# A change to a kernel

A Trainium2 kernel in raw Bass. Each change is traced through the code before it is run; then its result is given, and at the end why.

## The inputs

From the reference program:

~~~python
D_MODEL = 1024
BATCH = 1
SEQ = 256
DEPTH = 1
MLA_HEADS = 8
MLA_NOPE = 64
MLA_ROPE = 32
MLA_QK = MLA_NOPE + MLA_ROPE
MLA_V = 64
MLA_W = MLA_HEADS * MLA_V
MLA_Q_RANK = 256
MLA_KV_RANK = 128
ROPE_THETA = 10000.0
Q_BLOCK = 128
RWKV_HEADS = 8
RWKV_N = 64
RWKV_W = RWKV_HEADS * RWKV_N
DECAY_LORA = 64
AAA_LORA = 64
GATE_LORA = 128
MIX_W = MLA_W + RWKV_W
MLA_IN = MLA_Q_RANK + MLA_KV_RANK + MLA_ROPE
RWKV_IN = 3 * RWKV_W + DECAY_LORA + AAA_LORA + GATE_LORA
IN_W = MLA_IN + RWKV_IN
N_GROUPS = 4
EXPERTS_PER_GROUP = 8
N_EXPERTS = N_GROUPS * EXPERTS_PER_GROUP
TOP_K = 2
D_EXPERT = 256
NORM_EPS = 1e-6
LNX_EPS = 64e-5
DEPTH_2 = 2
D_PLE = 256
D_POOL = 512
D_CONV = D_MODEL - D_POOL
POOL_WINDOWS = (2, 4, 8, 16)
N_POOL_GROUPS = len(POOL_WINDOWS)
POOL_GROUP_DIM = D_POOL // N_POOL_GROUPS
CONV_WIDTH = 31
D_IN_PROJ = D_POOL + 2 * D_CONV
D_FF_DENSE = 2816
N_EXPERTS_2 = 8
D_FF_EXPERT = 3584
N_DENSE = (DEPTH_2 + 1) // 2
N_MOE = DEPTH_2 // 2
LN_EPS = 1e-5
def setup_inputs(seed=0):
    out = dict(first_inputs(seed))
    for name, value in second_inputs(seed + 1).items():
        if name != "x":
            out[name + "_2"] = value
    return out
def setup_inputs(seed=0):
    import zlib
    import numpy as np
    out = dict(_drawn_inputs(seed))
    spreads = {}
    factors = {'g_cq': 39.512,
     'rw_k_k': 44.671,
     'rw_k_a': 3.895,
     'rw_lnx_g': 7.944,
     'rw_lnx_b': 34.814,
     'b_group': 39.959,
     'b_expert': 22.173,
     'pool_scale_2': 5.848,
     'conv_b_2': 6.229,
     'conv_ln_g_2': 21.887,
     'conv_ln_b_2': 24.998,
     'g_kn': 16.512,
     'g_ckv': 3.293,
     'g_qn': 3.153,
     'g_mla_out': 6.902,
     'g_ffn': 4.526}
    for name, (base, spread) in spreads.items():
        noise = np.random.default_rng([zlib.crc32(name.encode()), seed]).standard_normal(out[name].shape)
        drawn = base * np.exp(spread * noise) if base else spread * noise
        out[name] = __import__('jax').numpy.asarray(drawn.astype(out[name].dtype))
    for name, factor in factors.items():
        out[name] = (out[name] * factor).astype(out[name].dtype)
    return out
~~~

## The kernel

This version passes the check below. Parts that the changes do not touch are left out, as marked.

~~~python
from contextlib import ExitStack
import numpy as np
import concourse.bass as bass
from concourse import mybir
F32 = mybir.dt.float32
I32 = mybir.dt.int32
U32 = mybir.dt.uint32
ALU = mybir.AluOpType
ACT = mybir.ActivationFunctionType
AX_X = mybir.AxisListType.X
RMAX = bass.bass_isa.ReduceOp.max
P = 128
D = 1024
S = 256
# ... lines 15 to 17 left out
H, NOPE, ROPE, VD = 8, 64, 32, 64
QK = NOPE + ROPE
HALF = ROPE // 2
# ... lines 21 to 70 left out
STEPS = {
# ... lines 72 to 96 left out
    "dve_front": [
# ... lines 98 to 105 left out
        "mixT 1", "x1 0", "x1 1",
# ... lines 107 to 116 left out
    "block2_pe": [
        "xT mix 0 0", "xT mix 0 1", "xT mix 0 2", "xT mix 0 3", "taps 0", "conv in 0 0", "conv in 0 1", "conv in 0 2",
        "conv 3 0", "conv sum 0", "pool 0", "conv squares 0", "mix 0", "xT ffn 0 0", "xT ffn 0 1", "xT ffn 0 2",
        "xT ffn 0 3", "up 0", "hT 0 0", "hT 0 1", "up 1", "hT 1 0", "hT 1 1", "up 2", "hT 2 0", "hT 2 1", "up 3",
# ... lines 121 to 123 left out
        "xT ffn 1 0", "xT ffn 1 1", "xT ffn 1 2", "xT ffn 1 3", "logits", "places", "pT 1", "ple 1", "xT ple 1 0",
        "xT ple 1 1", "ple gate 1 0 0", "xT ple 1 2", "xT ple 1 3", "ple gate 1 0 1", "ple gate 1 1 0", "ple gate 1 1 1",
    ],
    "block2_act": [
        "xT mix 0 0", "xT mix 0 1", "xT mix 0 2", "xT mix 0 3", "gate 0 0", "gate 0 1", "gate 0 2",
        "gate 0 3", "pool in 0", "conv 3 0", "squares 0", "conv std 0", "silu 0", "conv out 0", "ln1 std 0 0",
        "ln1 std 0 1", "xT ffn 0 0", "xT ffn 0 1", "xT ffn 0 2", "xT ffn 0 3", "silu 0 0", "silu 0 1", "silu 1 0",
# ... lines 131 to 134 left out
        "ln1 std 1 0", "ln1 std 1 1", "xT ffn 1 0", "xT ffn 1 1", "xT ffn 1 2", "xT ffn 1 3", "x kept 0", "x kept 1",
# ... lines 136 to 138 left out
    "block2_dve": [
        "pads 0", "taps 0", "conv in 0 0", "conv in 0 1", "conv in 0 2", "conv in 0 3", "conv 0", "pooled 0",
        "centred 0", "pool out 0", "conv var 0", "conv normed 0", "ln1 var 0 0", "ln1 0 0", "ln1 var 0 1", "ln1 0 1", "hidden 0 0",
        "hT 0 0", "hidden 0 1", "hT 0 1", "hidden 1 0", "hT 1 0", "hidden 1 1", "hT 1 1", "hidden 2 0", "hT 2 0",
        "hidden 2 1", "hT 2 1", "hidden 3 0", "hT 3 0", "hidden 3 1", "hT 3 1", "hidden 4 0", "hT 4 0", "hidden 4 1",
        "hT 4 1", "hidden 5 0", "hT 5 0", "hidden 5 1", "hT 5 1", "ffn 0", "ln2 var 0 0", "ln2 0 0", "ln2 var 0 1",
        "ln2 0 1", "x 0 0", "x 0 1", "pads 1", "taps 1", "conv in 1 0", "conv in 1 1", "conv in 1 2", "conv in 1 3",
        "conv 1", "pooled 1", "centred 1", "pool out 1", "conv var 1", "conv normed 1", "ln1 var 1 0", "ln1 1 0", "ln1 var 1 1",
        "ln1 1 1", "diffs", "mask", "over", "ln2 var 1 0", "ln2 1 0", "ln2 var 1 1", "ln2 1 1", "x 1 0 0",
# ... lines 148 to 150 left out
def build(nc, x, positions, g_mix, w_in, g_cq, w_uq, g_ckv, w_uk, w_uv, g_qn, g_kn, g_mla_out, rw_mu, rw_w0, rw_w2,
# ... lines 152 to 155 left out
    with ExitStack() as ctx:
# ... lines 157 to 163 left out
        x_sb = sb("x_sb", [P, TT, D])
        xn = sb("xn", [P, TT, D])
        xT = sb("xT", [P, KD, S])
# ... lines 167 to 170 left out
        before = sb("before", [P, P])
# ... lines 172 to 183 left out
        ps = ctx.enter_context(nc.psum_tensor("ps", [P, 8, 512], F32))
# ... lines 185 to 272 left out
        pool_step, act_step, dve_step = sem("pool_step"), sem("act_step"), sem("dve_step")
        consts = steps("consts")
        pe_f, act_f, dve_f = steps("pe_front"), steps("act_front"), steps("dve_front")
# ... lines 276 to 305 left out
        key, rank_e, rank_of, rev8, cap_of, count_of = (rt(E2) for _ in range(6))
# ... lines 307 to 351 left out
        used = sem("used")
# ... lines 353 to 376 left out
        def columns_of(bank, f):
            return ps[:, bank:bank + (f + 511) // 512, :].rearrange("p b n -> p (b n)")[:, 0:f]
# ... lines 379 to 423 left out
        def _(sp):
            for t in range(TT):
                sp.dma_start(x_sb[:, t, :], x[0, t * P:(t + 1) * P, :]).then_inc(ld_x, 16)
# ... lines 427 to 572 left out
            for t in range(TT):
                for n in range(2):
                    half = slice(n * 512, (n + 1) * 512)
                    sp.wait_ge(*bl["dve"](f"x 1 {t} {n}"))
                    sp.dma_start(out[0, t * P:(t + 1) * P, half], x_sb[:, t, half]).then_inc(out_written, 16)
            sp.wait_ge(out_written, 16 * 2 * TT)
        @block.gpsimd
        def _(pool):
# ... lines 581 to 597 left out
            link(pool.affine_select(out=before[:, :], in_=ones[:, :], compare_op=ALU.is_gt, fill=0.0, base=0,
# ... lines 599 to 651 left out
            pool.wait_ge(*dve_f("x1 1"))
# ... lines 653 to 661 left out
        def _(act):
# ... lines 663 to 669 left out
            for t in range(TT):
                act.wait_ge(ld_x, 16 * TT)
                act_f.raise_by(act.activation(xn[:, t, :], x_sb[:, t, :], ACT.Square, accum_out=ss_x[:, t:t + 1]), f"x squares {t}")
# ... lines 673 to 808 left out
            for t in range(TT):
                act.wait_ge(*dve_f("x1 1"))
                m1a.raise_by(act.activation(xn[:, t, :], x_sb[:, t, :], ACT.Square, accum_out=ss_x[:, t:t + 1]), f"squares {t}")
# ... lines 812 to 835 left out
            def mixer_act(l):
# ... lines 837 to 862 left out
                for t in range(TT):
                    act.wait_ge(*bd(f"ln1 var {l} {t}"))
                    ba.raise_by(act.activation(rstd[:, t:t + 1], rstd[:, t:t + 1], ACT.Sqrt), f"ln1 std {l} {t}")
# ... lines 866 to 893 left out
            turned_x(0, "ffn 0")
# ... lines 895 to 902 left out
            turned_x(1, "ffn 1")
            for t in range(TT):
                ba.raise_by(act.activation(xn[:, t, :], x_sb[:, t, :], ACT.Copy), f"x kept {t}")
# ... lines 906 to 969 left out
        def _(pe):
# ... lines 971 to 1132 left out
            def per_head(t, bank, left, right, **kw):
                for h in range(2 * J):
                    for c in range(2):
                        half = slice(N * c, N * c + N)
                        ins = mm(ps[half, bank, h * N:(h + 1) * N], left(half, h), right(half, h), **kw)
# ... lines 1138 to 1180 left out
                pe_f.raise_by(per_head(t, 2 + 4 * t, lambda p_, h: invT[p_, t, h, :], lambda p_, h: akv[p_, t, h, :], start=True,
                                       stop=True), f"u0 {t}")
                for c in range(2):
                    half = slice(N * c, N * c + N)
                    for h in range(2 * J):
                        par, j = h // J, h % J
                        ins = mm(ps[N * par:N * par + N, 4 * t + c, j * N:(j + 1) * N], kk_t[half, t, natural(h)], invT[half, t, h, :],
                                 start=True, stop=True)
                pe_f.raise_by(ins, f"w {t}")
            for c in range(NCH):
                t, half = c // 2, slice(N * (c % 2), N * (c % 2) + N)
                tok = slice(c * N, c * N + N)
                if c > 0:
                    pe.wait_ge(*act_f(f"w {t}" if c > 1 else "w 1"))
                    pe.wait_ge(*dve_f(f"state {c - 1}"))
                    for h in range(2 * J):
                        par, j = h // J, h % J
                        rows_h = slice(N * par, N * par + N)
                        ins = mm(ps[half, par, j * N:(j + 1) * N], w_sb[rows_h, t, c % 2, j, :], st[rows_h, j, :], start=True, stop=True)
                    pe_f.raise_by(ins, f"w s {c}")
                    if c == 3:
                        pe.wait_ge(*dve_f("y 1"))
                    for h in range(2 * J):
                        par, j = h // J, h % J
                        rows_h = slice(N * par, N * par + N)
                        ins = mm(ps[half, 4 + par, j * N:(j + 1) * N], rt_f[rows_h, j, tok], st[rows_h, j, :], start=True, stop=True)
                    pe_f.raise_by(ins, f"r s {c}")
                pe.wait_ge(*dve_f(f"u {c}"))
                if c < NCH - 1:
                    if c == 0:
                        pe.wait_ge(*act_f("g"))
                    for h in range(2 * J):
                        par, j = h // J, h % J
                        ins = mm(ps[N * par:N * par + N, 3, j * N:(j + 1) * N], b_t[half, t, natural(h)], u_t[half, t, h, :], start=True,
                                 stop=True)
                    pe_f.raise_by(ins, f"state {c}")
                if c == 0:
                    pe.wait_ge(*dve_f("u0"))
                if c >= 2:
                    pe.wait_ge(*dve_f(f"y {c - 2}"))
                for h in range(2 * J):
                    par, j = h // J, h % J
                    o = ps[half, 6, h * N:(h + 1) * N]
                    mm(o, gram[half, t, 1, par, j * N:(j + 1) * N], u_t[half, t, h, :], start=True, stop=False)
                    ins = mm(o, gram[half, t, 1, par, (J + j) * N:(J + j + 1) * N], v_t[half, t, natural(h)], start=False,
                             stop=True)
                pe_f.raise_by(ins, f"y {c}")
            pe.wait_ge(ld_wob, 16)
            for t in range(TT):
                pe.wait_ge(*dve_f(f"y gated {t}"))
                for j in range(J):
                    ins = turn_(ps[:, 7, j * P:(j + 1) * P], y_t[:, t, j * P:(j + 1) * P], ident[:, :])
                pe_f.raise_by(ins, f"yT {t}")
                pe.wait_ge(*dve_f(f"mixT {t}"))
                for n in range(2):
                    for k in range(4):
                        ins = mm(ps[:, 2 * t + n, :], mixT[:, 4 + k, t * P:(t + 1) * P], w_o_b[:, k, n * 512:(n + 1) * 512],
                                 start=(k == 0), stop=(k == 3))
                pe_f.raise_by(ins, f"w_o {t}")
            m1a, m1d, m1p = m1["act"], m1["dve"], m1["pe"]
            ba, bd, bp = bl["act"], bl["dve"], bl["pe"]
            def turn_tile(src, stage, name, t, waits):
                for w in waits:
                    pe.wait_ge(*w)
                for g in range(2):
                    for k in range(4):
                        ins = turn_(ps[:, 2 * t + g, k * P:(k + 1) * P], by_chunk(src[:, t, :])[:, 4 * g + k, :], ident[:, :])
                    stage.raise_by(ins, f"{name} {2 * t + g}")
            def turn_x(src, stage, name, waits):
                for t in range(TT):
                    turn_tile(src, stage, name, t, waits(t))
            def logits(experts, w, at):
                for t in range(TT):
                    for k in range(KD):
                        ins = mm(ps[:, 4 + t, at:at + experts], xT[:, k, t * P:(t + 1) * P], w[:, k, :], start=(k == 0),
                                 stop=(k == KD - 1))
                return ins
            def places(stage, n):
                mm(ps[:, 6, 0:n], before[:, :], mask[:, 0, 0:n], start=True, stop=True)
                mm(ps[:, 6, n:2 * n], ones[:, :], mask[:, 0, 0:n], start=True, stop=False)
# ... lines 1261 to 1273 stand in the diff
                    for t in range(TT):
                        ins = mm(ps[:, k // 4, (k % 4) * P:(k % 4 + 1) * P], by_chunk(xn[:, t, :])[:, k, :], ga_sel[:, t, :],
                                 start=(t == 0), stop=(t == TT - 1))
                ins.then_inc(q_gath, 1)
                for t in range(TT):
                    ins = turn_(ps[:, 3, 256 + t * P:256 + (t + 1) * P], sc_sel[:, t, :], ident[:, :])
                ins.then_inc(q_turn, 1)
                pe.wait_ge(q_xg, it + 1)
                for n in range(2):
                    for j in range(4):
                        pe.wait_ge(piece1[half_place(4 * n + j)], (it + 1) * 16)
                    for k in range(KD):
                        for j in range(4):
                            at = half_place(4 * n + j) * HALFP
                            ins = mm(ps[32 * j:32 * j + 32, 2, n * F1:(n + 1) * F1], xg[:, k, 32 * j:32 * j + 32],
                                     ring[:, at + k * F1:at + (k + 1) * F1], start=(k == 0), stop=(k == KD - 1),
                                     tile_position=(0, 32 * j))
                    ins.then_inc(used1, 4)
                pe.wait_ge(q_hid, it + 1)
                for c in range(2):
                    ins = turn_(ps[:, 3, c * P:(c + 1) * P], hh[:, 0, 0:F1].rearrange("p (q c) -> p c q", c=2)[:, c, :], ident[:, :])
                ins.then_inc(q_hT, 1)
                pe.wait_ge(q_hTs, it + 1)
                for j in range(4):
                    pe.wait_ge(piece1[half_place(8 + j)], (it + 1) * 16)
                for n in range(2):
                    for c in range(2):
                        for j in range(4):
                            at = half_place(8 + j) * HALFP + c * D + n * 512
                            ins = mm(ps[32 * j:32 * j + 32, 4 + n, :], hT[:, c, 32 * j:32 * j + 32], ring[:, at:at + 512],
                                     start=(c == 0), stop=(c == 1), tile_position=(0, 32 * j))
                ins.then_inc(used1, 4)
                pe.wait_ge(q_yg, it + 1)
                pe.wait_ge(q_scT, it + 1)
                for t in range(TT):
                    if t == 1:
                        pe.wait_ge(q_add, 2 * it + 2)
                    for n in range(2):
                        ins = mm(ps[:, 6 + n, :], sc_T[:, t, :], yg[:, n * 512:(n + 1) * 512], start=True, stop=True)
                    ins.then_inc(q_scat, 1)
            with pe.Fori(0, NQ) as q:
                quad_pe(q)
            extra = pe.value_load(over_i[0:1, 0:1], min_val=0, max_val=S // CAP1 - 1)
            with pe.If(extra > 0):
                with pe.Fori(1, extra + 1) as r:
                    with pe.Fori(0, NQ) as q:
                        quad_pe(r * NQ + q)
                pe.drain().then_inc(more_done1, 1)
            def has(n):
                pe.wait_ge(landed[(n + 1) % PLACES], 16 * (n // PLACES + 1))
            def mixer_pe(l, n0):
                turn_x(x_sb, bp, f"xT mix {l}", lambda t: [m1d("done") if l == 0 else bd(f"x 0 {t}")])
                if l == 0:
                    pe.wait_ge(ld_conv, 16)
                ins = turn_(ps[:, 6, 0:CW * NPC], conv_rows[0:CW * NPC, l, :], ident[0:CW * NPC, 0:CW * NPC])
                for r in range(4):
                    for g in range(4):
                        ins = mm(ps[TILE * r:TILE * (r + 1), 6, P + 16 * g:P + 16 * (g + 1)],
                                 conv_rows[0:CW * NPC, l, TILE * g:TILE * (g + 1)],
                                 ident[0:CW * NPC, :].rearrange("q (i m) -> q i m", m=16)[:, :, 4 * r + 2:4 * r + 4],
                                 start=True, stop=True, tile_position=(0, TILE * r))
                bp.raise_by(ins, f"taps {l}")
                has(n0)
                has(n0 + 1)
                pe.wait_ge(*ba(f"xT mix {l} 3"))
                def project(n, i, bank, half):
                    w = chunked(place(n0 + n), 512)
                    for k in range(KD):
                        ins = mm(ps[:, bank, half * S:(half + 1) * S], w[:, k, i * P:(i + 1) * P], xT[:, k, :], start=(k == 0),
                                 stop=(k == KD - 1))
                    return ins
                for i in range(NPC):
                    project(0, i, i, 0)
                    ins = project(1, i, i, 1)
                    if i < NPC - 1:
                        bp.raise_by(ins, f"conv in {l} {i}")
                    else:
                        ins.then_inc(used, 2)
                has(n0 + 2)
                for i in range(NPC):
# ... lines 1354 to 1407 left out
            def last_ple_pe():
# ... lines 1409 to 1428 left out
                turn_tile(x_sb, bp, "xT ple 1", 0, [bd("ln2 1 0")])
# ... lines 1430 to 1432 left out
                turn_tile(x_sb, bp, "xT ple 1", 1, [bd("ln2 1 1")])
# ... lines 1434 to 1436 left out
                gate(1, 1)
            def ple_pe(l, n0):
                pe.wait_ge(ld_p, 16 * TT * (l + 1))
                pe.wait_ge(*bd(f"ffn {l}"))
                for k in range(2):
                    for t in range(TT):
                        ins = turn_(ps[:, 0, k * S + t * P:k * S + (t + 1) * P], p_sb[t][:, k * P:(k + 1) * P], ident[:, :])
                bp.raise_by(ins, f"pT {l}")
                has(n0)
                wp = place(n0)[:, 0:2 * D].rearrange("p (k n) -> p k n", k=2)
                pe.wait_ge(*ba(f"pT {l}"))
                for t in range(TT):
                    for n in range(2):
                        for k in range(2):
                            ins = mm(ps[:, 4 + 2 * t + n, :], pT[:, k, t * P:(t + 1) * P], wp[:, k, n * 512:(n + 1) * 512],
                                     start=(k == 0), stop=(k == 1))
                ins.then_inc(used, 1)
                has(n0 + 1)
                has(n0 + 2)
                wg = [place(n0 + 1 + a).rearrange("p (k n) -> p k n", k=4) for a in range(2)]
                for t in range(TT):
                    turn_tile(x_sb, bp, f"xT ple {l}", t, [bd(f"ln2 {l} {t}")])
                    pe.wait_ge(*ba(f"xT ple {l} {2 * t + 1}"))
                    for n in range(2):
                        for k in range(KD):
                            ins = mm(ps[:, 2 * t + n, :], xT[:, k, t * P:(t + 1) * P], wg[k // 4][:, k % 4, n * 512:(n + 1) * 512],
                                     start=(k == 0), stop=(k == KD - 1))
                    if t == 0:
                        bp.raise_by(ins, f"ple gate {l} {t}")
                    else:
                        ins.then_inc(used, 2)
            mixer_pe(0, MIX0)
            turn_x(x_sb, bp, "xT ffn 0", lambda t: [bd(f"ln1 0 {t}")])
            pe.wait_ge(*ba("xT ffn 0 3"))
            def dense_down(u, t):
                n_c = UD[u] // P
                n2 = DENSE0 + DENSE.index(("w2", u))
                if t == 0:
                    has(n2)
                pe.wait_ge(*bd(f"hT {u} {t}"))
                w = place(n2)[:, 0:n_c * D].rearrange("p (c n) -> p c n", c=n_c)
                for n in range(2):
                    for c in range(n_c):
                        ins = mm(ps[:, 4 + 2 * t + n, :], hT[:, c, :], w[:, c, n * 512:(n + 1) * 512], start=(u == 0 and c == 0),
                                 stop=(u == len(UD) - 1 and c == n_c - 1))
                if t == 1:
                    ins.then_inc(used, 1)
            def dense_turn(u, t):
                n_c = UD[u] // P
                pe.wait_ge(*bd(f"hidden {u} {t}"))
                v = hh[:, t, 0:UD[u]].rearrange("p (c q) -> p c q", c=n_c)
                for c in range(n_c):
                    ins = turn_(ps[:, 3, c * P:(c + 1) * P], v[:, c, :], ident[:, :])
                bp.raise_by(ins, f"hT {u} {t}")
            before_ = None
            for u in range(len(UD)):
                n1, n3 = DENSE0 + DENSE.index(("w1", u)), DENSE0 + DENSE.index(("w3", u))
                has(n1)
                has(n3)
                for t in range(TT):
                    if u > 0:
                        pe.wait_ge(*ba(f"silu {u - 1} {t}"))
                    for k in range(KD):
                        ins = mm(ps[:, t, 0:UD[u]], xT[:, k, t * P:(t + 1) * P], chunked(place(n1), UD[u])[:, k, :],
                                 start=(k == 0), stop=(k == KD - 1))
                    if t == 1:
                        ins.then_inc(used, 1)
                    if before_:
                        dense_turn(*before_)
                    for k in range(KD):
                        ins = mm(ps[:, 2, 0:UD[u]], xT[:, k, t * P:(t + 1) * P], chunked(place(n3), UD[u])[:, k, :],
                                 start=(k == 0), stop=(k == KD - 1))
                    if t == 0:
                        bp.raise_by(ins, f"up {u}")
                    else:
                        ins.then_inc(used, 1)
                    if before_:
                        dense_down(*before_)
                    before_ = (u, t)
            dense_turn(*before_)
# ... lines 1517 to 1527 stand in the diff
                for i in range(4):
                    for t in range(TT):
                        ins = mm(ps[:, (7, 3)[step], i * P:(i + 1) * P], by_chunk(xn[:, t, :])[:, 4 * step + i, :], p_ga[:, t, 0, :],
                                 start=(t == 0), stop=(t == TT - 1))
                ins.then_inc(p_gath, 1)
            def gather_narrow():
                pe.wait_ge(p_sel, 2)
                pe.wait_ge(p_xg, 1)
                n = WIDTHS[0][1]
                for k in range(KD):
                    for t in range(TT):
                        ins = mm(ps[:, 7, k * n:(k + 1) * n], by_chunk(xn[:, t, :])[:, k, :], p_ga[:, t, 1, 0:n],
                                 start=(t == 0), stop=(t == TT - 1))
                ins.then_inc(p_gath, 1)
            def gather_both(p, step):
                if step == 0:
                    pe.wait_ge(p_sel, 2 * p + 2)
                    pe.wait_ge(p_scT, 2 * p)
                w0, w1 = WIDTHS[p]
                n = w0 + w1
                for i in range(2):
                    to = ps[:, (7, 3, 0, 1)[step], i * n:(i + 1) * n]
                    for t in range(TT):
                        if w0 == P:
                            of = p_ga[:, t, :, :].rearrange("p m s -> p (m s)")[:, 0:n]
                        else:
                            of, to = p_ga[:, t, :, 0:w1], ps[:, (7, 3, 0, 1)[step], i * n:(i + 1) * n].rearrange("p (m s) -> p m s", m=2)
                        ins = mm(to, by_chunk(xn[:, t, :])[:, 2 * step + i, :], of, start=(t == 0), stop=(t == TT - 1))
                ins.then_inc(p_gath, 1)
            def pair_scatter(p, step):
                if step == 0:
                    pe.wait_ge(p_scT, 2 * p)
                    pe.wait_ge(p_yg_s, 2 * p)
                pe.wait_ge(p_add, 4 * (p - 1) + step + 1)
                t, n = step // 2, step % 2
                mm(ps[:, 7, :], p_scT2[:, 0, t, :], p_yg[:, n * 512:(n + 1) * 512], start=True, stop=False)
                if WIDTHS[p - 1][1] == SMALL:
                    half = slice(SMALL * n, SMALL * (n + 1))
                    ins = mm(ps[:, 7, :], p_scT2[half, 1, t, :], p_yn[half, 0:512], start=False, stop=True)
                else:
                    ins = mm(ps[:, 7, :], p_scT2[:, 1, t, :], p_yn[:, n * 512:(n + 1) * 512], start=False, stop=True)
                ins.then_inc(p_scat, 1)
            def last_scatter(t):
                if t == 0:
                    pe.wait_ge(p_scT, 2 * (PAIRS - 1) + 4)
                    pe.wait_ge(p_yg_s, 2 * (PAIRS - 1) + 3)
                for n, y in enumerate((p_yg, p_yn)):
                    if (t, n) == (0, 1):
                        pe.wait_ge(p_y_last, 1)
                    ins = mm(ps[:, 2 * t + n, :], p_scT2[:, n, t, :], y[:, 0:512], start=True, stop=True)
                ins.then_inc(p_scat, 1)
            def pair_pe(p):
                widths, last = WIDTHS[p], p == PAIRS - 1
                x_p = pair_x(widths)
                def slots_k(m, k):
                    return x_p[:, k, 0:widths[0]] if m == 0 else x_p[:, k, widths[0]:]
                def has_piece(m, what, u, a):
                    n = MOE0 + p * len(PAIR) + PAIR.index((m, what, u, a))
                    has(n)
                    return place(n)
                def rows_of(m, what, u, a):
                    f = PARTS[u][1]
                    rows_k = PLACE // f
                    w = has_piece(m, what, u, a).rearrange("p (k f) -> p k f", f=f)
                    n, up_side = widths[m], int(what == "w3")
                    parts = P // n
                    bank = (2, 1)[m] * up_side
                    for i in range(rows_k):
                        k = rows_k * a + i
                        start, stop = k == 0, k == KD - 1
                        if parts == 1:
                            for b in range(f // 512):
                                ins = mm(ps[:, bank + b, :], slots_k(m, k), w[:, i, b * 512:(b + 1) * 512], start=start, stop=stop)
                            continue
                        for j in range(parts):
                            c = f // parts
                            columns = w[:, i, c * j:c * (j + 1)]
                            if c == P:
                                columns = w[:, i, :].rearrange("p (j q c) -> p j c q", j=2, c=2)[:, j // 2, j % 2, :]
                            ins = mm(ps[n * j:n * (j + 1), bank, 0:c], slots_k(m, k), columns, start=start, stop=stop,
# ... lines 1608 to 1707 left out
            def expert_pe(e):
# ... lines 1709 to 1714 left out
                def rows_of(what, u, bank):
                    w = chunked(has_piece(what, u), 512)
                    for k in range(KD):
                        ins = mm(ps[:, bank, :], xg[:, k, :], w[:, k, :], start=(k == 0), stop=(k == KD - 1))
# ... lines 1719 to 1769 left out
        def _(dve):
# ... lines 1771 to 1784 left out
            for t in range(TT):
                mark(dve_f, ts(by_chunk(xn[:, t, :]), eighths(x_sb[:, t, :]), rs_x[:, t:t + 1], None, ALU.mult), f"xn {t}")
# ... lines 1787 to 1827 left out
            for t in range(TT):
# ... lines 1829 to 1845 left out
                x1, x2 = qk[:, t, :, NOPE:NOPE + HALF], qk[:, t, :, NOPE + HALF:]
                prod = [rope_t[:, n, :].rearrange("p (h d) -> p h d", h=2 * H) for n in range(4)]
                sin, cos = spread(trig[:, 0, t, :], 1, 2 * H), spread(trig[:, 1, t, :], 1, 2 * H)
                link(tt(prod[0], x1, cos, ALU.mult))
                link(tt(prod[1], x2, sin, ALU.mult))
                link(tt(prod[2], x2, cos, ALU.mult))
                link(tt(prod[3], x1, sin, ALU.mult))
                link(tt(x1, prod[0], prod[1], ALU.subtract))
# ... lines 1854 to 1919 left out
            for t in range(TT):
                dve.wait_ge(*pe_f(f"w_o mla {t}"))
                x_t = x_sb[:, t, :].rearrange("p (b n) -> p b n", b=2)
# ... lines 1923 to 1982 left out
            def centre(t):
                y_h, mean_h, _ = heads_of(t)
# ... lines 1985 to 1987 left out
            def variance(t):
                _, _, var_h = heads_of(t)
# ... lines 1990 to 1992 left out
            def gated(t):
                y_h, _, var_h = heads_of(t)
# ... lines 1995 to 2027 left out
            for t in range(TT):
                dve.wait_ge(*pe_f(f"w_o {t}"))
                x_t = x_sb[:, t, :].rearrange("p (b n) -> p b n", b=2)
                mark(dve_f, tt(x_t, x_t, ps[:, 2 * t:2 * t + 2, :], ALU.add), f"x1 {t}")
# ... lines 2032 to 2057 left out
            for t in range(TT):
                mark(m1d, ts(by_chunk(xn[:, t, :]), eighths(x_sb[:, t, :]), rs_x[:, t:t + 1], None, ALU.mult), f"xn {t}")
# ... lines 2060 to 2089 left out
            def quad_dve(q, it, shifted=None):
# ... lines 2091 to 2107 left out
                for t in range(TT):
                    dve.wait_ge(q_scat, it * 2 + (t + 1))
                    x_t = x_sb[:, t, :].rearrange("p (b n) -> p b n", b=2)
# ... lines 2111 to 2125 left out
            def layer_norm(l, which, gain, bias, t):
                x_t = x_sb[:, t, :]
                for b in range(2):
                    link(dve.bn_stats(stats[:, t, b, :], x_sb[:, t, b * 512:(b + 1) * 512]))
# ... lines 2130 to 2137 left out
            def mixer_dve(l):
# ... lines 2139 to 2184 left out
                for t in range(TT):
                    dve.wait_ge(*(bp(f"mix {l}") if t == 0 else read((MIX0, MIX1)[l] + 5)))
                    b = 4 + 2 * t
                    x_t = x_sb[:, t, :].rearrange("p (b n) -> p b n", b=2)
                    link(stt(x_t, x_t, ALPHA, ps[:, b:b + 2, :], ALU.mult, ALU.add))
                    layer_norm(l, "ln1", 0, 1, t)
            def tail_dve(l):
# ... lines 2192 to 2194 left out
                for t in range(TT):
# ... lines 2196 to 2198 left out
                    mark(bd, tt(x_sb[:, t, :], x_sb[:, t, :], gate_s[:, t, :], ALU.add), f"x {l} {t}")
# ... lines 2200 to 2208 left out
            for t in range(TT):
                x_t = x_sb[:, t, :].rearrange("p (b n) -> p b n", b=2)
# ... lines 2211 to 2213 left out
            mark(bd, ins, "ffn 0")
# ... lines 2215 to 2271 left out
            def pair_add(p, step):
# ... lines 2273 to 2276 left out
                x_t = x_sb[:, t, n * 512:(n + 1) * 512]
                dve.tensor_tensor(x_t, x_t, ps[:, 7, :], ALU.add).then_inc(p_add, 1)
            def last_add(t):
# ... lines 2280 to 2282 left out
                x_t = x_sb[:, t, :].rearrange("p (b n) -> p b n", b=2)
# ... lines 2284 to 2338 left out
            ts(x_sb[:, :, :], x_sb[:, :, :], ALPHA, None, ALU.mult).then_inc(p_add, 1)
# ... lines 2340 to 2353 left out
            def add_y(n, t):
                dve.wait_ge(e_scat, 2 * n + (t - 1))
                x_t = x_sb[:, t, :].rearrange("p (b n) -> p b n", b=2)
# ... lines 2357 to 2395 left out
            for t in range(TT):
                for n in range(2):
# ... lines 2398 to 2401 left out
                    mark(bd, tt(x_sb[:, t, half], x_sb[:, t, half], g_t, ALU.add), f"x 1 {t} {n}")
# ... lines 2403 to 2421 left out
~~~

## The check

Each version is built for the chip and then run in the instruction-level simulator with its race detector on. The run must end, and the outputs must be finite and agree with the reference within bounds. A version can fail by a data race, a semaphore race, a deadlock, NaN or inf, wrong values, a read of memory that it has not written, or a refusal by the build. The simulator fills memory that was never written with NaN and refuses most reads of bytes that still belong to an earlier tile.

## Change 1, to the kernel above

~~~diff
--- before.py
+++ after.py
@@ -1261,13 +1261,20 @@
                 mm(ps[:, 6, n:2 * n], before[:, :], mask[:, 1, 0:n], start=False, stop=True)
                 mm(ps[:, 6, 2 * n:3 * n], ones[:, :], mask[:, 0, 0:n], start=True, stop=False)
                 stage.raise_by(mm(ps[:, 6, 2 * n:3 * n], ones[:, :], mask[:, 1, 0:n], start=False, stop=True), "places")
+            def keep_warm(n, bank=7):
+                for _ in range(n):
+                    mm(ps[:, bank, 0:2 * P], before[:, :], x_sb[:, 0, 0:2 * P], start=True, stop=True)
+            pe.wait_ge(*dve_f("x1 0"))
+            keep_warm(11)
             turn_x(xn, m1p, "xT", lambda t: [m1d(f"xn {t}"), dve_f("x1 1")])
             pe.wait_ge(ld_rtr, 16 * 5)
             pe.wait_ge(*m1d("xT 3"))
             logits(NG, wg_sb, 0)
             m1p.raise_by(logits(E1, we_sb, 8), "logits")
+            keep_warm(14)
             pe.wait_ge(*m1d("mask"))
             places(m1p, E1)
+            keep_warm(6)
             def quad_pe(it):
                 pe.wait_ge(q_sel, it + 1)
                 for k in range(KD):
@@ -1517,11 +1524,15 @@
             dense_down(*before_)
             ple_pe(0, PLE0)
             mixer_pe(1, MIX1)
-            turn_x(x_sb, bp, "xT ffn 1", lambda t: [bd(f"ln1 1 {t}")])
+            turn_tile(x_sb, bp, "xT ffn 1", 0, [bd("ln1 1 0")])
+            keep_warm(11, 3)
+            turn_tile(x_sb, bp, "xT ffn 1", 1, [bd("ln1 1 1")])
             pe.wait_ge(*ba("xT ffn 1 3"))
             bp.raise_by(logits(E2, w_router, 8), "logits")
+            keep_warm(6)
             pe.wait_ge(*bd("mask"))
             places(bp, E2)
+            keep_warm(3)
             def gather_wide(step):
                 if step == 0:
                     pe.wait_ge(p_sel, 1)
~~~

### Trace

1. The diff, in order.
 - New helper `keep_warm(n, bank=7)`: each trip is one matmul into `ps[:, bank, 0:256]`, with stationary `before[:, :]` and moving `x_sb[:, 0, 0:256]`. It increments nothing.
 - New wait on `dve_f("x1 0")`, then `keep_warm(11)` in bank 7, ahead of `turn_x(xn, ...)`.
 - `keep_warm(14)` in bank 7 after the first `logits`, ahead of the mask wait.
 - `keep_warm(6)` in bank 7 after the first `places`.
 - `turn_x` for `xT ffn 1` is unrolled into two `turn_tile` calls with `keep_warm(11, 3)` in bank 3 between them.
 - `keep_warm(6)` after the second `logits` and `keep_warm(3)` after the second `places`, both in bank 7.

2. Legality of the operands. `x_sb` is `[P, TT, D]`, so the moving operand is 128 by 256. `before` is 128 by 128. The output is 256 fp32 columns, 1 KiB of a 2 KiB bank. `ps` is F32 and the output is PSUM. The PSUM page of the Trainium skill allows one matmul output within one bank, so the shape is legal. No added byte is claimed.

3. Are the flags harmful? Each warm matmul has `start=True, stop=True`, which clears the written-bits of the whole bank. A group open in that bank would be damaged. At the first three calls the PE's previous groups (w_o, logits, places) are closed and sit in banks 0 to 3, 4 and 5, and 6. At the bank 3 call the preceding transposes went to banks 0 and 1. At the last two calls the preceding groups are in banks 4 to 6. No open group shares bank 7 or 3.

4. First call, bank 7. Its last PE writes are `ps[:, 7, j * P:(j + 1) * P]`, the transposes `yT 1`. Before `w_o 1` the PE waits on `dve_f("mixT 1")`, and `mixT` is what the matmuls then read, so the turned data was taken from bank 7 by that point. `x1 1` may still run on DVE, but reads `ps[:, 2:4, :]`; bank 7 is separate.

5. First call, the SBUF reads. `x_sb[:, 0]` is written by `x1 0`, and the new wait names that step. `x1 1` writes only `x_sb[:, 1]`. The wait adds no cycle: `x1 0` needs `w_o 0`, raised earlier, and the DVE list puts `x1 0` before `x1 1`.
 Who writes `before`? GpSimd, by `link(pool.affine_select(out=before[:, :], ...))`. It precedes the pool's `pool.wait_ge(*dve_f("x1 1"))` in its code, so it does not depend on the new point. Whether the PE has already waited for that step lies in omitted lines; the printed code does not settle it.

6. Second and third calls. The transposes and logits use banks 0 to 5, and `places` bank 6. The next use of bank 7 is `ps[:, 6 + n, :]` in `quad_pe`, on the same engine; the skill states that matmuls complete in program order. DVE touches that output after `dve.wait_ge(q_scat, it * 2 + (t + 1))`: for it=0, t=0 a value of 1, which the first scatter raises after all the warm matmuls. The same wait guards the DVE addition into `x_sb[:, 0]`, so the warm reads of `x_sb` are over before that write. This block closes.

7. The split `turn_x`. `turn_x` loops `turn_tile(src, stage, name, t, waits(t))`; the unrolled calls carry the same waits, names and order: `xT ffn 1 0`, `1 1`, `1 2`, `1 3`. The step list for the PE is unchanged, and `keep_warm` raises no step.

8. Bank 3 during `keep_warm(11, 3)`. Conv input 3 lands in bank 3 in `mixer_pe(1)`. The call follows the wait on `bd("ln1 1 0")`, and DVE's list places `conv in 1 3`, `conv 1`, `pooled 1` and `conv normed 1` before it. ACT's `conv out` must feed the mix that `ln1 1 0` takes. DVE may still be reading `ps[:, b:b + 2, :]` with t=1, banks 6 and 7; bank 3 avoids that, which explains the argument. Afterwards `turn_tile` with t=1 overwrites banks 2 and 3 on the same engine. The read of `x_sb[:, 0]` is after its layer norm.

9. `keep_warm(6)` after the second logits, bank 7. DVE's read of banks 6 and 7 for t=1 precedes `ln1 1 1`, which the PE has waited for. Bank 7 is free, and `gather_wide(0)` later rewrites it from the PE.

10. The question is who writes `x_sb` next in this block. Here the layer does not wait for a scatter: DVE runs `ts(x_sb[:, :, :], x_sb[:, :, :], ALPHA, None, ALU.mult).then_inc(p_add, 1)`. That overwrites all of `x_sb`, including columns 0 to 255 of tile 0. Before the change, the PE's last read of `x_sb` here was `turn_tile` for `xT ffn 1`; the gathers read `xn`, the copy that ACT's `x kept 0` and `x kept 1` make. Hence the scaling needs only the transposes and the copy finished.

11. Orders available to the scaling. `xT ffn 1 3` reaches DVE through ACT; the `logits` step through `diffs`; the `places` step through the selection. `keep_warm(6)` stands before `places`, so a DVE wait on `places` covers it by PE order. `keep_warm(3)` stands after the raise on `places` and increments nothing. The first PE increment behind it is `ins.then_inc(p_gath, 1)` in a gather, which first waits on `p_sel`.

12. Does DVE wait for a `p_gath` before the scaling? The lines directly above it are left out. The printed consumer is `pair_scatter`, waiting `p_add >= 4 * (p - 1) + step + 1`, so for p=1, step=0 a value of 1, met by the scaling. Nothing printed ties the scaling to a gather. Unless an omitted line does, three PE reads of `x_sb[:, 0, 0:256]` and the DVE write are unordered. The product in bank 7 is discarded, so values would not suffer; the fault would be the race itself.

13. Weighing. Deadlock is excluded by step 5, PSUM collisions by steps 4, 6, 8 and 9, and wrong values are unlikely since no warm product is read. The riskiest access is the `x_sb` read of `keep_warm(3)` against the in-place `ALPHA` scaling, with no printed ordering. The forecast is a data race, with doubt resting on the omitted waits before the scaling.

Verdict before the run: it fails with a data race (chance of passing: 36 in 100).

### Result

The version passed the check. It also gave the right result on a Trainium2 chip.

## Why change 1 passed

A near version failed with a data race:

~~~text
PsumBankConflict: PSUM bank conflict (core 0): DVE READ(ps) and the earlier PE WRITE(ps) both use PSUM bank 7, partitions 0-31, and nothing orders them: the earlier instruction is PE instruction #3059 and engine DVE is only synchronized with PE instructions through #3045.
Prior Instruction I-4711 :  PE Matmult out=[dt.float32@ps_set+3584:[[4096, 128], [1, 256]]] in=[dt.float32@x_sb_set:[[2048, 128], [1, 256]], dt.float32@before_set:[[128, 128], [1, 128]]] start_tensor_calc=True stop_tensor_calc=True tile_size=(128, 128) tile_position=(0, 0) 
[cut]
~~~

From that version to this one:

~~~diff
--- before.py
+++ after.py
@@ -1262,7 +1262,7 @@
                 mm(ps[:, 6, 2 * n:3 * n], ones[:, :], mask[:, 0, 0:n], start=True, stop=False)
                 stage.raise_by(mm(ps[:, 6, 2 * n:3 * n], ones[:, :], mask[:, 1, 0:n], start=False, stop=True), "places")
-            def keep_warm(n):
+            def keep_warm(n, bank=7):
                 for _ in range(n):
-                    mm(ps[:, 7, 0:2 * P], before[:, :], x_sb[:, 0, 0:2 * P], start=True, stop=True)
+                    mm(ps[:, bank, 0:2 * P], before[:, :], x_sb[:, 0, 0:2 * P], start=True, stop=True)
             pe.wait_ge(*dve_f("x1 0"))
             keep_warm(11)
@@ -1526,5 +1526,5 @@
             mixer_pe(1, MIX1)
             turn_tile(x_sb, bp, "xT ffn 1", 0, [bd("ln1 1 0")])
-            keep_warm(11)
+            keep_warm(11, 3)
             turn_tile(x_sb, bp, "xT ffn 1", 1, [bd("ln1 1 1")])
             pe.wait_ge(*ba("xT ffn 1 3"))
~~~

The riskiest place is the warm-up between the two `turn_tile` calls of `xT ffn 1`. Only `bd("ln1 1 0")` has been waited for by then, so DVE may still be in the t=1 trip of `mixer_dve(1)`. There `b = 4 + 2 * t` gives 6, and `stt(x_t, x_t, ALPHA, ps[:, b:b + 2, :], ...)` reads banks 6 and 7.

The near version's `keep_warm(11)` wrote bank 7 at that point. Its message names a DVE read and an earlier PE write of bank 7, with nothing ordering them. The printed write starts at element 3584 = 7 × 512, 256 columns wide, with `x_sb` and `before` as operands. The DVE instruction is not printed; the t=1 `stt` is the likely one.

The deciding rule is the message's: two engines on one PSUM bank and quadrant need an ordering. The PSUM page agrees, since it has any two of TensorE, ScalarE and VectorE collide when they access one bank and quadrant at once.

`keep_warm(11, 3)` moves the writes to bank 3, outside 6 and 7. The next printed PE write there, `turn_tile` with t=1 (banks 2 and 3), follows on the same engine. The later bank 7 calls come after the PE has waited, through `turn_tile`, for `bd("ln1 1 1")`, which follows that `stt`.

The trace in hindsight. Step 13 went wrong. Step 12 writes "Nothing printed ties the scaling to a gather", which holds for the printed lines, and leaves room for an omitted wait; step 13 makes that a data race. Its forecast assumed that no wait ties DVE's `ts(x_sb[:, :, :], ..., ALPHA, ...)` to PE work after the three matmuls. The printed code shows no such gap. It shows that the first gather's `p_gath` increment stands behind those matmuls on the PE, so a wait on it would cover their reads, and it breaks off just above the scaling. That pair was open, not faulty, and did not support a race as the likeliest outcome. The passing run reports no race there; which wait orders the pair is not printed.

Step 8 had the real point: banks 6 and 7 may still be read, "which explains the argument". Its case for bank 3 being free names only DVE and ACT steps in list order, and the mixer's later use of bank 3 is not wholly printed. The counts of banks and of `q_scat` are right.

To carry over. When discarded matmuls are added between two waits, check their PSUM bank against every bank another engine may still read under the waits already passed; here `ln1 1 0` did not cover the t=1 read of banks 6 and 7.
